# A change to a kernel

A Trainium2 kernel in raw Bass. Each change is traced through the code before it is run; then its result is given, and at the end why.

## The inputs

From the reference program:

~~~python
D_MODEL = 1024
BATCH = 1
SEQ = 256
DEPTH = 2
CHUNK = 64
N_A_LAYERS = DEPTH // 2
N_B_LAYERS = DEPTH - N_A_LAYERS
M_HEADS = 4
M_QK_DIM = D_MODEL // (2 * M_HEADS)
M_V_DIM = D_MODEL // M_HEADS
M_QK_WIDTH = M_HEADS * M_QK_DIM
M_V_WIDTH = M_HEADS * M_V_DIM
M_IN_WIDTH = 2 * M_QK_WIDTH + 2 * M_V_WIDTH + 2 * M_HEADS
GATE_SOFTCAP = 15.0
MH_NORM_EPS = 1e-6
A_HEADS = 16
A_KV_HEADS = 4
A_HEAD_DIM = D_MODEL // A_HEADS
A_GROUP = A_HEADS // A_KV_HEADS
A_KV_WIDTH = A_KV_HEADS * A_HEAD_DIM
WINDOW = 128
WINDOW_CHUNKS = WINDOW // CHUNK
ROPE_THETA = 10000.0
N_EXPERTS = 16
N_GROUPS = 4
EXPERTS_PER_GROUP = N_EXPERTS // N_GROUPS
TOP_K = 2
D_FF_EXPERT = D_MODEL // 2
DN_ALPHA = (2.0 * DEPTH) ** 0.25
DN_BETA = (8.0 * DEPTH) ** -0.25
LN_EPS = 1e-5
kernel_name = 'yoco_mlstm_swa_sink_grouped_moe_deepnorm'
~~~

The reference program's inputs, by name, type and shape:

~~~text
x: float32 [1, 256, 1024]
w_in_a: float32 [1, 1024, 3080]
b_gates_a: float32 [1, 8]
mh_norm_a: float32 [1, 1024]
w_out_a: float32 [1, 1024, 1024]
w_kv_shared: float32 [1024, 512]
w_q_b: float32 [1, 1024, 1024]
sinks_b: float32 [1, 16]
w_out_b: float32 [1, 1024, 1024]
w_router: float32 [1024, 16]
b_router: float32 [16]
w_gu: float32 [2, 16, 1024, 1024]
w_down: float32 [2, 16, 512, 1024]
ln_g: float32 [2, 2, 1024]
ln_b: float32 [2, 2, 1024]
~~~

## The kernel

This version passes the check below. Parts that the changes do not touch are left out, as marked.

~~~python
import concourse.bass as bass
from concourse import mybir
from contextlib import ExitStack
F32 = mybir.dt.float32
I32 = mybir.dt.int32
ACT = mybir.ActivationFunctionType
ALU = mybir.AluOpType
AX_X = mybir.AxisListType.X
SEQ, D = 256, 1024
P = 128
NT = SEQ // P
KC = D // P
HALF = 512
# ... lines 14 to 16 left out
A_HEADS, A_KV, DH, CHUNK = 16, 4, 64, 64
PAIRS = A_HEADS // 2
KV_W = A_KV * DH
EXPERTS, GROUPS, FF = 16, 4, 512
# ... lines 21 to 25 left out
START = 2
U = 4
TURNS = EXPERTS // U
ALPHA = 4.0 ** 0.25
CAP = 15.0
LN_EPS, MH_EPS = 1e-5, 1e-6
LOW = -1.0e30
NG, ND = 4, 2
G_MIX = [0, 20]
# ... lines 35 to 37 left out
def build(nc, x, w_in_a, b_gates_a, mh_norm_a, w_out_a, w_kv_shared, w_q_b, sinks_b, w_out_b,
          w_router, b_router, w_gu, w_down, ln_g, ln_b, rope, out):
    ctx = ExitStack()
    with ctx:
        def sb(name, shape, dt=F32):
            return ctx.enter_context(nc.sbuf_tensor(name, shape, dt))
        def sem(name):
            return ctx.enter_context(nc.semaphore(name))
        big = [sb(f"big{n}", [P, KC, D]) for n in range(NG)]
        small = [sb(f"small{n}", [P, FC, D]) for n in range(ND)]
        ident = sb("ident", [P, P])
# ... lines 49 to 56 left out
        hT = sb("hT", [P, KC, SEQ])
        bufA = sb("bufA", [P, 2048])
        bufB = sb("bufB", [P, 2048])
        bufC = sb("bufC", [P, 1536])
# ... lines 61 to 67 stand in the diff
        w_gate = v_shift[:, :, :].rearrange("p t n -> p (t n)")[:, 0:KC * GW].rearrange("p (k n) -> p k n", k=KC)
        qkT = bufA[:, :].rearrange("p (g n) -> p g n", g=8)
        gate_o = bufA[:, :].rearrange("p (t n) -> p t n", t=NT)
        val = bufB[:, :].rearrange("p (t n) -> p t n", t=NT)
        wts = bufC[:, :].rearrange("p (h n) -> p h n", h=M_HEADS)
        lane = [bufC[0:M_HEADS, n * SEQ:(n + 1) * SEQ] for n in range(6)]
# ... lines 74 to 80 stand in the diff
        probT = [bufA[:, 1024 + n * 512:1024 + (n + 1) * 512] for n in range(2)]
        res = gate_o
        xe = [bufB[:, 0:1024].rearrange("p (k s) -> p k s", k=KC),
              hT[:, 4:8, :].rearrange("p k n -> p (k n)").rearrange("p (k s) -> p k s", k=KC)]
# ... lines 85 to 89 left out
        heT = bufC[:, 1280:1536]
        spill_w = hT[:, 0:4, :].rearrange("p k n -> p (k n)")
        r_logit = st[:, 0:32]
        r_prob = st[:, 32:64].rearrange("p (t e) -> p t e", t=NT)
# ... lines 94 to 99 stand in the diff
        oh = ro[:, 2, :].rearrange("p (t e) -> p t e", t=NT)
        pos = sb("pos", [P, EXPERTS, NT])
        gate = sb("gate", [P, EXPERTS, NT])
        extra_f = sb("extra_f", [P, 4])
        extra = sb("extra", [P, 1], I32)
        ln = st[:, 0:40].rearrange("p (t n) -> p t n", t=NT)
        pb = [ctx.enter_context(nc.psum_tensor(f"pb{n}", [P, HALF], F32)) for n in range(8)]
        big_in = [[sem(f"big_in{n}_{q}") for q in range(4)] for n in range(NG)]
        small_in = [[sem(f"small_in{n}_{q}") for q in range(2)] for n in range(ND)]
        x_in = [sem(f"x_in{t}") for t in range(NT)]
        gates_w_in, params_in = sem("gates_w_in"), sem("params_in")
        gate_zero = sem("gate_zero")
        consts = sem("consts")
        turned = sem("turned")
        hT_dve, hT_act = sem("hT_dve"), sem("hT_act")
        qk_done, qk_sb = sem("qk_done"), sem("qk_sb")
        gates_done, gates_read = sem("gates_done"), sem("gates_read")
        v_done, v_sb = sem("v_done"), sem("v_sb")
        lanes_ready = sem("lanes_ready")
        small_T, small_sb = sem("small_T"), sem("small_sb")
        m_bcast, s_done = sem("m_bcast"), sem("s_done")
        w_arg, w_exp, w_masked, p_ready = sem("w_arg"), sem("w_exp"), sem("w_masked"), sem("p_ready")
        o_done, o_sb, mh_bcast = sem("o_done"), sem("o_sb"), sem("mh_bcast")
        den_done, den_inv = sem("den_done"), sem("den_inv")
        num_done, sq_done, hn_ready = sem("num_done"), sem("sq_done"), sem("hn_ready")
# ... lines 125 to 130 stand in the diff
        x_got, x_sb = sem("x_got"), sem("x_sb")
        gu_done, silu_done, he_ready = sem("gu_done"), sem("silu_done"), sem("he_ready")
        heT_done, heT_sb, back_sb = sem("heT_done"), sem("heT_sb"), sem("back_sb")
        mh_used, num_sb, std_ready, rms_in, rms_std, gated = (
            sem("mh_used"), sem("num_sb"), sem("std_ready"), sem("rms_in"), sem("rms_std"), sem("gated"))
        inv_ready = sem("inv_ready")
# ... lines 137 to 143 stand in the diff
        sc_done, mx_ready, e_done, es_done, pn_ready, pT_done, pT_sb, pv_done, outT_sb = (
            sem("sc_done"), sem("mx_ready"), sem("e_done"), sem("es_done"), sem("pn_ready"), sem("pT_done"),
            sem("pT_sb"), sem("pv_done"), sem("outT_sb"))
        shift_zero = sem("shift_zero")
        dch, ach = sem("dch"), sem("ach")
        stored = sem("stored")
# ... lines 150 to 154 left out
        SCB = [[[0, 1], [4, 5]], [[2, 3], [6, 7]]]
        SC_ORDER = [(t, par, jj) for t in range(NT) for jj in range(2) for par in range(2)]
        @block.sync
        def _(sp):
            def load_big(n, src):
                buf, sems, _ = big_at(n)
                v = src.rearrange("(k p) n -> p k n", p=P)
                for q in range(4):
                    sp.dma_start(buf[:, 2 * q:2 * q + 2, :], v[:, 2 * q:2 * q + 2, :]).then_inc(sems[q], 16)
            def load_small(n, src):
                buf, sems, _ = small_at(n)
                v = src.rearrange("(k p) n -> p k n", p=P)
                for q in range(2):
                    sp.dma_start(buf[:, 2 * q:2 * q + 2, :], v[:, 2 * q:2 * q + 2, :]).then_inc(sems[q], 16)
            for t in range(NT):
                sp.dma_start(h[:, t, :], x[0, t * P:(t + 1) * P, :]).then_inc(x_in[t], 16)
# ... lines 171 to 178 left out
            for l in range(2):
# ... lines 180 to 185 left out
                if l == 0:
                    load_dn(0)
                    load_dn(1)
                    sp.wait_ge(qk_done, 8)
                    load_gu(0)
                    sp.wait_ge(v_done, 4)
                    load_gu(1)
                    sp.wait_ge(o_done, 4)
                    load_gu(2)
                    sp.wait_ge(mix_done, 4)
                    load_gu(3)
                else:
                    sp.wait_ge(y_done, DONE - 1)
# ... lines 199 to 201 left out
                    for q in range(2):
                        sp.dma_start(bv[:, 4 * q:4 * q + 4, :], v[:, 4 * q:4 * q + 4, :]).then_inc(sems[q], 16)
                    sp.wait_ge(gu_done, DONE)
# ... lines 205 to 208 left out
                    sp.wait_ge(y_done, DONE)
                    load_dn(0)
                    sp.wait_ge(q_done, 4)
                    load_gu(2)
                    sp.wait_ge(qT_done, 4)
                    load_dn(1)
                    sp.wait_ge(mix_done, 12)
                    load_gu(3)
                def next_gu(e, i=0):
                    sp.wait_ge(gu_done, i * U + (DONE + e - 3))
                    load_gu(i * U + e, e)
                def next_dn(e, i=0):
                    sp.wait_ge(y_done, i * U + (DONE + e - 1))
# ... lines 222 to 234 left out
                for e in range(e + 1, EXPERTS):
                    next_dn(e)
                s = ov[l]
# ... lines 238 to 244 stand in the diff
                            for k in range(KC + FC):
                                sp.wait_ge(s["w_used"], n0 + (k + START))
                                src = (w_gu[l, bass.ds(e, 1), k * P:(k + 1) * P, :] if k < KC else
# ... lines 248 to 256 stand in the diff
            nc.gpsimd.memset(ident[:, :], 0.0).then_inc(consts, 1)
            nc.gpsimd.memset(zero[:, :], 0.0).then_inc(consts, 1)
            pool.wait_ge(consts, 3)
            nc.gpsimd.affine_select(out=ident[:, :], in_=ident[:, :], compare_op=ALU.not_equal, fill=1.0, base=0,
# ... lines 261 to 272 left out
            for hd in range(M_HEADS):
                pool.wait_ge(w_exp, hd + 1)
                for blk in range(2):
                    d = wts[:, hd, 256 * blk:256 * blk + P]
                    nc.gpsimd.tensor_tensor(d, d, tri[:, :], ALU.mult).then_inc(w_masked, 1)
            for n in range(8):
# ... lines 279 to 281 left out
                nc.gpsimd.tensor_tensor(p3, p3, st[:, o + 16:o + 20].rearrange("p (s o) -> p s o", o=1).to_broadcast([P, 4, P]),
                                        ALU.mult).then_inc(pn_ready, 1)
        NCONST = 7 + (USED < SLOTS)
        @block.tensor
        def _(pe):
            mm = nc.tensor.matmul
# ... lines 288 to 290 left out
            def turn(src, n, t, j, bank0):
                for kk in range(4):
                    k = 4 * j + kk
# ... lines 294 to 299 stand in the diff
            def project(n, t, c, bank, done):
                w = big_at(n)[0]
                for k in range(KC):
                    if t == 0 and c == 0 and k % 2 == 0:
                        wait_big(n, k // 2)
                    last = mm(pb[bank][:, :], hT[:, k, t * P:(t + 1) * P], w[:, k, c * HALF:(c + 1) * HALF],
                              start=k == 0, stop=k == KC - 1)
                last.then_inc(done, 1)
# ... lines 308 to 361 left out
            for t in range(NT):
                for hd in range(M_HEADS):
                    c = t * M_HEADS + hd
                    for s in range(t + 1):
                        lo = (s + t) * P
                        last = mm(pb[7][:, c:c + 1], wts[:, hd, lo:lo + P], ones[:, 0:1], start=s == 0, stop=s == t)
            last.then_inc(den_done, 1)
            for hd in range(M_HEADS):
                for t in range(NT):
                    for s in range(t + 1):
                        lo = (s + t) * P
# ... lines 373 to 379 stand in the diff
                last = bcast_row(bank, 8, c)
            last.then_inc(mh_bcast, 1)
            pe.wait_ge(w_arg, 2 * M_HEADS)
            project(2, 1, 0, 5, o_done)
# ... lines 384 to 389 left out
            for c in range(2):
                project(3, 0, c, c, mix_done)
            pe.wait_ge(gated, 2)
            for j in range(2):
# ... lines 394 to 412 stand in the diff
                       skip_group_check=True)
                pe.wait_ge(chosen, l + 1)
                mm(pb[1][:, 0:16], tri[:, :], oh[:, 0, :], start=True, stop=True)
                mm(pb[1][:, 16:32], ones[:, 0:1].to_broadcast([P, P]), oh[:, 0, :], start=True, stop=False)
# ... lines 417 to 430 stand in the diff
                            last.then_inc(x_got, 1)
                def gate_up(u, i, E0, P0):
                    n = G_EXP[l] + u
                    w = big_at(n)[0]
                    pe.wait_ge(he_ready, E0 + u)
                    for k in range(KC):
                        if k % 2 == 0:
                            wait_big(n, k // 2, i)
                        if u % 2 == 0 and k % 4 == 0:
                            pe.wait_ge(x_sb, (P0 + u // 2) * 2 + (k // 4 + 1 - START))
# ... lines 441 to 446 left out
                def inner_T(u, E0, P0):
                    pe.wait_ge(he_ready, E0 + (u + 1))
                    pe.wait_ge(heT_sb, E0 + u)
                    if u % 2:
                        pe.wait_ge(pickg_ready, P0 + (u // 2 + 1))
                    else:
                        pe.wait_ge(back_sb, P0 + u // 2)
# ... lines 454 to 477 left out
                def scatter(m, E0, P0, last_one):
                    pe.wait_ge(y_sb, (E0 + 2 * m) * 2 + (4 - START))
                    pe.wait_ge(back_sb, P0 + (m + 1))
                    for t in range(NT):
                        for c in range(2):
                            ins = mm(pb[4 + 2 * t + c][:, :], back[:, t * P:(t + 1) * P],
                                     ye[:, c * HALF:(c + 1) * HALF], start=False, stop=last_one,
                                     skip_group_check=True)
                            if last_one:
                                ins.then_inc(mix_done, 1)
                def one_turn(i, first, final):
                    E0 = EXPERTS * l + i * U + START
                    P0 = PAIRS_E * l + i * 2 + START
                    for m in range(2):
# ... lines 492 to 506 left out
                        elif not (final and m == 0):
                            gather(m + 2, P0, range(4))
                        down(b, i, E0)
                        if over:
                            pe.wait_ge(back_sb, P0 + (m + 1))
# ... lines 512 to 518 stand in the diff
                with pe.Fori(1, TURNS - 1) as i:
                    one_turn(i, False, False)
                one_turn(TURNS - 1, False, True)
                overflow(l)
                bcast_row(2, 4 + 2 * l + 1, 1).then_inc(ln_rows, 1)
            def overflow(l):
# ... lines 525 to 531 stand in the diff
                            pe.wait_ge(s["pick"], n + 1)
                            for half in range(2):
                                if half:
# ... lines 535 to 542 left out
                            for k in range(KC):
                                pe.wait_ge(s["w_in"], (n * (KC + FC) + (k + 1)) * 16)
# ... lines 545 to 559 left out
                            for kk in range(FC):
                                pe.wait_ge(s["w_in"], (n * (KC + FC) + (KC + kk + 1)) * 16)
                                hf, jj = kk // 2, kk % 2
# ... lines 563 to 575 left out
                    bcast_row(0, 2 * l + 1, 1)
                    bcast_row(3, 4 + 2 * l + 1, 0)
            def big_zero(b):
# ... lines 579 to 587 stand in the diff
                wait_hT(3, t)
                for k in range(KC):
                    if t == 0 and k % 4 == 0:
# ... lines 591 to 596 left out
            for g in range(A_KV):
                for t in range(NT):
                    c = (g % 2) * SEQ + t * P
                    last = nc.tensor.transpose(pb[4 + g // 2][:, c:c + P],
                                               kdup[:, t, g, :, :].rearrange("p d n -> p (d n)"), ident[:, :])
                if g % 2:
                    last.then_inc(kT_done, 1)
            def turn_q(t):
# ... lines 605 to 631 stand in the diff
                    t, par, jj = SC_ORDER[n]
                    pe.wait_ge(pn_ready, n + 1)
                    for s in range(4):
# ... lines 635 to 652 stand in the diff
            project(G_MIX[1], 1, 0, 2, q_done)
            attend(0)
            project(G_MIX[1], 1, 1, 3, q_done)
# ... lines 656 to 658 left out
            wo = G_MIX[1] + 1
            pe.wait_ge(outT_sb, 2)
            project(wo, 0, 0, 0, mix_done)
            attend(4)
            project(wo, 0, 1, 1, mix_done)
# ... lines 664 to 671 stand in the diff
            A = nc.scalar.activation
            n_ach = [0]
            def link(ins):
                n_ach[0] += 1
                ins.then_inc(ach, 1)
                act.wait_ge(ach, n_ach[0])
# ... lines 678 to 685 left out
            def take_hT(n, t, bank0):
                act.wait_ge(turned, 4 * n + 2 * t + 2)
                A(hT[:, 4:8, t * P:(t + 1) * P], pb[bank0 + 2 * t + 1][:, :].rearrange("p (k n) -> p k n", k=4),
                  ACT.Copy).then_inc(hT_act, 1)
            def ln_std_part(n, t):
                act.wait_ge(ln_std_in, NT * n + t + 1)
                A(ln[:, t, 15:16], ln[:, t, 14:15], ACT.Sqrt).then_inc(ln_std, 1)
            for t in range(NT):
                take_hT(0, t, 4)
            act.dma_start(rows[0:4, :], ln_g.rearrange("l w n -> (l w) n")).then_inc(params_in, 16)
            act.dma_start(rows[4:8, :], ln_b.rearrange("l w n -> (l w) n")).then_inc(params_in, 16)
# ... lines 697 to 703 stand in the diff
                act.wait_ge(qk_done, 2 * (g // 2) + 2)
                A(qkT[:, g, :], pb[g // 2][:, (g % 2) * SEQ:(g % 2 + 1) * SEQ], ACT.Copy,
# ... lines 706 to 708 left out
            A(tanh_rows, pb[4][0:GW, 0:SEQ], ACT.Tanh, bias=b_gate[:, 0:1], scale=1.0 / CAP).then_inc(gates_read, 1)
            act.wait_ge(gates_read, 1)
            link(A(lane[2], tanh_rows[32:GW, :], ACT.Exp, scale=-CAP))
            A(lane[2], lane[2], ACT.Ln, bias=ones[0:M_HEADS, 0:1]).then_inc(a2d, 1)
            for n, bank in enumerate((5, 6, 7, 4)):
                act.wait_ge(v_done, n + 1)
                A(val[:, n // 2, (n % 2) * HALF:(n % 2 + 1) * HALF], pb[bank][:, :], ACT.Copy).then_inc(v_sb, 1)
            act.wait_ge(d2a, 2)
            A(st[:, 8:16], st[:, 8:16], ACT.Exp).then_inc(a2d, 1)
            for hd in range(M_HEADS):
                act.wait_ge(w_arg, 2 * hd + 2)
                A(wts[:, hd, :], wts[:, hd, :], ACT.Exp).then_inc(w_exp, 1)
            def o_gate(n, bank):
                act.wait_ge(o_done, n + 1)
                A(gate_o[:, n // 2, (n % 2) * HALF:(n % 2 + 1) * HALF], pb[bank][:, :], ACT.Sigmoid).then_inc(o_sb, 1)
# ... lines 724 to 727 left out
            for hd in range(M_HEADS):
                act.wait_ge(num_done, hd + 1)
                for t in range(NT):
                    c = t * M_HEADS + hd
                    A(wts[:, hd, t * P:t * P + M_V], pb[hd][:, t * M_V:(t + 1) * M_V], ACT.Square,
                      scale=st[:, 16 + c:17 + c], accum_out=st[:, 24 + c:25 + c]).then_inc(sq_done, 1)
                    act.wait_ge(sq_done, hd * 2 + t + 1)
            act.wait_ge(rms_in, 1)
            A(st[:, 32:40], st[:, 32:40], ACT.Sqrt).then_inc(rms_std, 1)
            act.wait_ge(std_ready, 1)
            for t in range(NT):
                for hd in range(M_HEADS):
                    c = 40 + t * M_HEADS + hd
                    A(val[:, t, hd * M_V:(hd + 1) * M_V], pb[hd][:, t * M_V:(t + 1) * M_V], ACT.Copy,
                      scale=st[:, c:c + 1]).then_inc(num_sb, 1)
            o_gate(2, 5)
# ... lines 744 to 759 stand in the diff
                    act.wait_ge(y_done, E0 + (u + 1))
                    A(ye[p:p + 64, HALF:2 * HALF], pb[2][64:128, :], ACT.Copy).then_inc(y_sb, 1)
                def silu(u, E0):
                    act.wait_ge(gu_done, E0 + (u + 1))
                    A(act_g[u % 2], pb[0][:, 0:256], ACT.Silu).then_inc(silu_done, 1)
                def one_turn(i, final):
                    E0 = EXPERTS * l + i * U + START
                    P0 = EXPERTS // 2 * l + i * 2 + START
                    for m in range(2):
# ... lines 769 to 771 left out
                        if not over:
                            take_x(m + 1, P0, 1)
                            silu(2 * m + 2, E0)
                            if not final:
                                take_x(m + 2, P0, 0)
# ... lines 777 to 783 stand in the diff
                    one_turn(i, False)
                one_turn(TURNS - 1, True)
                s = ov[l]
                rounds = act.value_load(extra[0:1, 0:1], min_val=0, max_val=3)
                with act.If(rounds > 0):
                    with act.Fori(0, rounds) as j:
                        with act.Fori(0, EXPERTS) as e:
                            n = j * EXPERTS + e
                            for half in range(2):
                                act.wait_ge(s["x"], n * 2 + (half + 1))
                                A(xe[0][:, 4 * half:4 * half + 4, :].rearrange("p k s -> p (k s)"), pb[1][:, :], ACT.Copy
                                  ).then_inc(s["xs"], 1)
                            act.wait_ge(s["w_used"], n * (KC + FC) + (KC + START))
                            A(act_g[0], pb[0][:, 0:256], ACT.Silu).then_inc(s["silu"], 1)
# ... lines 798 to 803 left out
            for t in range(NT):
# ... lines 805 to 808 left out
                A(v_shift[64:128, t, :], pb[t][0:64, KV_W:2 * KV_W], ACT.Copy).then_inc(v_split, 1)
            for b in range(2):
                act.wait_ge(kT_done, b + 1)
                A(kT[:, 2 * b:2 * b + 2, :].rearrange("p g n -> p (g n)"), pb[4 + b][:, :], ACT.Copy).then_inc(kT_sb, 1)
# ... lines 813 to 820 stand in the diff
                act.wait_ge(mx_ready, n + 1)
                if n >= 2:
# ... lines 823 to 828 left out
                A(st[:, o + 8:o + 12], st[:, o + 8:o + 12], ACT.Exp).then_inc(e_done, 1)
            take_qT(0)
            for n in range(4):
                exps(n)
# ... lines 833 to 840 stand in the diff
            V = nc.vector
            n_dch = [0]
            def link(ins):
                n_dch[0] += 1
                ins.then_inc(dch, 1)
                dve.wait_ge(dch, n_dch[0])
            def take_hT(n, t, bank0):
                dve.wait_ge(turned, 4 * n + 2 * t + 1)
                V.tensor_copy(hT[:, 0:4, t * P:(t + 1) * P], pb[bank0 + 2 * t][:, :].rearrange("p (k n) -> p k n", k=4)
                              ).then_inc(hT_dve, 1)
            def ln_sum(n, t, src, bank0):
# ... lines 852 to 864 stand in the diff
                for c in range(2):
                    cc = slice(c * HALF, (c + 1) * HALF)
                    V.scalar_tensor_tensor(out=src[:, t, cc], in0=src[:, t, cc], scalar=ln[:, t, 12:13],
                                           in1=pb[g_banks[c]][:, :], op0=ALU.subtract, op1=ALU.mult)
                dve.wait_ge(ln_std, NT * n + t + 1)
# ... lines 870 to 878 stand in the diff
                take_hT(0, t, 4)
            dve.wait_ge(gates_w_in, 64)
            V.tensor_scalar(b_gate[:, :], b_gate[:, :], 1.0 / CAP, None, ALU.mult).then_inc(d2a, 1)
# ... lines 882 to 887 left out
            V.tensor_tensor(lane[5], lane[1], lane[2], ALU.subtract).then_inc(lanes_ready, 1)
            dve.wait_ge(small_T, 1)
            link(V.tensor_copy(st[:, 0:8], pb[4][:, 0:8]))
            V.tensor_scalar(st[:, 8:16], pb[4][:, 8:16], 88.0, None, ALU.min).then_inc(d2a, 1)
# ... lines 892 to 894 left out
            for hd in range(M_HEADS):
                mb = pb[5 + hd // 2][:, (hd % 2) * SEQ:(hd % 2 + 1) * SEQ]
                V.tensor_scalar(wts[:, hd, 0:SEQ], mb, st[:, hd:hd + 1], 0.0, ALU.add, ALU.min).then_inc(w_arg, 1)
                V.tensor_scalar(wts[:, hd, SEQ:SEQ + P], mb[:, P:SEQ], st[:, 4 + hd:5 + hd], 0.0, ALU.add, ALU.min
                                ).then_inc(w_arg, 1)
            for hd in range(M_HEADS):
                dve.wait_ge(s_done, hd + 1)
                dve.wait_ge(w_masked, 2 * hd + 2)
                V.tensor_tensor(wts[:, hd, :], wts[:, hd, :], pb[hd][:, 0:SEQ + P], ALU.mult).then_inc(p_ready, 1)
# ... lines 904 to 909 left out
            V.reciprocal(st[:, 16:24], st[:, 40:48]).then_inc(den_inv, 1)
            dve.wait_ge(sq_done, 8)
            V.tensor_scalar(st[:, 32:40], st[:, 24:32], 1.0 / M_V, MH_EPS, ALU.mult, ALU.add).then_inc(rms_in, 1)
            dve.wait_ge(rms_std, 1)
            link(V.reciprocal(st[:, 40:48], st[:, 32:40]))
            V.tensor_tensor(st[:, 40:48], st[:, 40:48], st[:, 16:24], ALU.mult).then_inc(std_ready, 1)
            dve.wait_ge(mh_bcast, 1)
            for t in range(NT):
                for c, bank in ((0, 7), (1, 4)):
                    cc = slice(c * HALF, (c + 1) * HALF)
                    dve.wait_ge(o_sb, 2 * t + c + 1)
                    dve.wait_ge(num_sb, M_HEADS * (t + 1))
                    link(V.tensor_tensor(gate_o[:, t, cc], gate_o[:, t, cc], pb[bank][:, :], ALU.mult))
                    ins = V.tensor_tensor(val[:, t, cc], val[:, t, cc], gate_o[:, t, cc], ALU.mult)
                ins.then_inc(gated, 1)
                take_hT(1, t, 0)
# ... lines 926 to 939 stand in the diff
                link(V.reciprocal(r_s[:, 4:6], r_s[:, 2:4]))
                link(V.tensor_tensor(r_prob, lg, b3(r_s[:, 4:6], 16), ALU.mult))
                link(V.tensor_tensor(r_sel, r_prob, b_rt[:, :].rearrange("p (o e) -> p o e", o=1).to_broadcast([P, NT, 16]), ALU.add))
                s4 = st[:, 64:96].rearrange("p (q a b) -> p q a b", a=2, b=2)
                hi = r_logit[:, 0:16].rearrange("p (q a) -> p q a", a=2)
                lo = r_logit[:, 16:32].rearrange("p (q a) -> p q a", a=2)
# ... lines 946 to 969 left out
                V.tensor_tensor(oh, oh1, oh2, ALU.add).then_inc(chosen, 1)
# ... lines 971 to 980 left out
            def count_rounds(l):
# ... lines 982 to 985 left out
                V.tensor_copy(extra[:, :], extra_f[:, 1:2]).then_inc(lists, 1)
# ... lines 987 to 993 left out
            def experts(l):
                def one_turn(i, final):
                    E0 = EXPERTS * l + i * U + START
                    P0 = EXPERTS // 2 * l + i * 2 + START
                    for m in range(2):
# ... lines 999 to 1001 left out
                        if not final:
                            dve.wait_ge(x_got, (P0 + m) * 2 + (2 - START))
                            dve.wait_ge(pickg_ready, P0 + (m + 1))
# ... lines 1005 to 1012 left out
                def times_up(u, E0):
                    dve.wait_ge(silu_done, E0 + (u + 1))
                    V.tensor_tensor(act_g[u % 2], act_g[u % 2], pb[0][:, 256:512], ALU.mult).then_inc(he_ready, 1)
# ... lines 1016 to 1020 left out
                def take_y(u, E0):
                    p = (u % 2) * 64
                    dve.wait_ge(y_done, E0 + (u + 1))
                    V.tensor_copy(ye[p:p + 64, 0:HALF], pb[2][0:64, :]).then_inc(y_sb, 1)
# ... lines 1025 to 1038 left out
            def overflow(l):
                s = ov[l]
                rounds = dve.value_load(extra[0:1, 0:1], min_val=0, max_val=3)
                with dve.If(rounds > 0):
                    with dve.Fori(0, rounds) as j:
                        V.tensor_scalar(pos[:, :, :], pos[:, :, :], float(USED), None, ALU.subtract).then_inc(s["dve"], 1)
                        with dve.Fori(0, EXPERTS) as e:
# ... lines 1046 to 1051 left out
                            V.tensor_tensor(act_g[0], act_g[0], pb[0][:, 256:512], ALU.mult).then_inc(s["he"], 1)
# ... lines 1053 to 1055 left out
                            dve.wait_ge(s["w_used"], n * (KC + FC) + (KC + FC + START))
                            V.tensor_copy(ye[0:64, 0:HALF], pb[2][0:64, :])
                            V.tensor_copy(ye[0:64, HALF:2 * HALF], pb[2][64:128, :]).then_inc(s["ys"], 1)
                            dve.wait_ge(s["z"], n + 1)
                            dve.wait_ge(s["zs"], n * 4 + START)
                            for t in range(NT):
                                for c in range(2):
                                    cc = slice(c * HALF, (c + 1) * HALF)
# ... lines 1064 to 1073 stand in the diff
                    ln_sum(2 * l + 1, t, res, 4)
                overflow(l)
                for t in range(NT):
# ... lines 1077 to 1100 left out
                       ).then_inc(q_rotd, 1)
            inv = float(DH) ** -0.5
            def soft_in(n):
# ... lines 1104 to 1118 stand in the diff
                link(V.tensor_tensor(st[:, o:o + 4], st[:, o + 8:o + 12], st[:, o + 12:o + 16], ALU.add))
                V.reciprocal(st[:, o + 16:o + 20], st[:, o:o + 4]).then_inc(inv_ready, 1)
            def soft_T(n):
                t, par, jj = SC_ORDER[n]
                dve.wait_ge(pT_done, n + 1)
# ... lines 1124 to 1130 stand in the diff
                rotate_q(0, c)
            for n0 in (0, 4):
                for n in range(n0, n0 + 4):
                    soft_in(n)
                for nn in (n0, n0 + 2):
# ... lines 1136 to 1139 left out
                    if n0 == 0:
                        rotate_q(1, nn // 2)
                    take_out(nn + 1)
# ... lines 1143 to 1148 stand in the diff
def kernel(**inputs):
    import numpy as _np
    import concourse.bacc as _bacc
# ... lines 1152 to 1168 left out
~~~

## The check

Each version is built for the chip and then run in the instruction-level simulator with its race detector on. The run must end, and the outputs must be finite and agree with the reference within bounds. A version can fail by a data race, a semaphore race, a deadlock, NaN or inf, wrong values, a read of memory that it has not written, or a refusal by the build. The simulator fills memory that was never written with NaN and refuses most reads of bytes that still belong to an earlier tile.

## Change 1, to the kernel above

~~~diff
--- before.py
+++ after.py
@@ -61,7 +61,7 @@
         v_shift = sb("v_shift", [P, NT, KV_W])
         w_rt = sb("w_rt", [P, KC, EXPERTS])
         b_rt = sb("b_rt", [P, EXPERTS])
-        sink = sb("sink", [P, A_HEADS])
+        sink = sb("sink", [P, A_HEADS // 2])
         b_gate = sb("b_gate", [GW, 1])
         cs = sb("cs", [P, NT, DH])
         st = sb("st", [P, 160])
@@ -74,7 +74,7 @@
         tanh_rows = bufC[0:GW, 0:SEQ]
         kdup = bufB[:, 0:1024].rearrange("p (t g d n) -> p t g d n", t=NT, g=A_KV, d=2)
         q_rot = [bufA[:, 0:1024], small[D_KV % ND][:, 0, :]]
-        qT = bufB[:, :].rearrange("p (j n) -> p j n", j=PAIRS)
+        qT = bufB[:, :].rearrange("p (g c r q) -> p g c r q", g=A_KV, c=SEQ // CHUNK, r=2)
         kT = bufC[:, 0:1024].rearrange("p (g n) -> p g n", g=A_KV)
         v_tok = bufC[:, 1024:1536].rearrange("p (t n) -> p t n", t=NT)
         prob = [bufA[:, n * 512:(n + 1) * 512] for n in range(2)]
@@ -94,6 +94,7 @@
         r_sel = st[:, 64:96].rearrange("p (t e) -> p t e", t=NT)
         r_a = st[:, 96:128].rearrange("p (t e) -> p t e", t=NT)
         r_s = st[:, 128:160]
+        lgT = bufC[0:EXPERTS, 0:SEQ]
         ro = bufC[:, 1280:1376].rearrange("p (a n) -> p a n", a=3)
         oh1 = ro[:, 0, :].rearrange("p (t e) -> p t e", t=NT)
         oh2 = ro[:, 1, :].rearrange("p (t e) -> p t e", t=NT)
@@ -125,6 +126,7 @@
         a2d, d2a = sem("a2d"), sem("d2a")
         mix_done = sem("mix_done")
         ln_rows, ln_std_in, ln_std, ln_ready = sem("ln_rows"), sem("ln_std_in"), sem("ln_std"), sem("ln_ready")
+        lgT_done, lgT_sb = sem("lgT_done"), sem("lgT_sb")
         logits, rt_exp_in, rt_exp, chosen, placed, lists = (
             sem("logits"), sem("rt_exp_in"), sem("rt_exp"), sem("chosen"), sem("placed"), sem("lists"))
         pick_ready, pickg_ready = sem("pick_ready"), sem("pickg_ready")
@@ -137,7 +139,6 @@
         y_done, y_sb = sem("y_done"), sem("y_sb")
         ov = [{n: sem(f"ov{l}_{n}") for n in ("w_in", "w_used", "pick", "x", "xs", "gu", "silu", "he", "t",
                                                "ts", "y", "ys", "z", "zs", "dve")} for l in range(2)]
-        res_ready, mix_res = sem("res_ready"), sem("mix_res")
         kv_done, v_split, k_rot, q_done, q_rotd, kT_done, kT_sb, qT_done, qT_sb, q_moved = (
             sem("kv_done"), sem("v_split"), sem("k_rot"), sem("q_done"), sem("q_rotd"), sem("kT_done"),
             sem("kT_sb"), sem("qT_done"), sem("qT_sb"), sem("q_moved"))
@@ -238,7 +239,7 @@
                 sp.wait_ge(lists, l + 1)
                 rounds = sp.value_load(extra[0:1, 0:1], min_val=0, max_val=3)
                 with sp.If(rounds > 0):
-                    sp.wait_ge(res_ready, 4 * (l + 1))
+                    sp.wait_ge(s["dve"], 1)
                     with sp.Fori(0, rounds) as j:
                         with sp.Fori(0, EXPERTS) as e:
                             n0 = (j * EXPERTS + e) * (KC + FC)
@@ -248,9 +249,11 @@
                                        w_down[l, bass.ds(e, 1), (k - KC) * P:(k - KC + 1) * P, :])
                                 sp.dma_start(spill_w, src.rearrange("a p n -> (a p) n")).then_inc(s["w_in"], 16)
             for t in range(NT):
-                sp.wait_ge(ln_ready, 3 * NT + t + 1)
-                sp.dma_start(out[0, t * P:(t + 1) * P, :], h[:, t, :]).then_inc(stored, 16)
-            sp.wait_ge(stored, 16 * NT)
+                for c in range(2):
+                    sp.wait_ge(ln_ready, 2 * (3 * NT + t) + c + 1)
+                    sp.dma_start(out[0, t * P:(t + 1) * P, c * HALF:(c + 1) * HALF],
+                                 h[:, t, c * HALF:(c + 1) * HALF]).then_inc(stored, 16)
+            sp.wait_ge(stored, 16 * 2 * NT)
         @block.gpsimd
         def _(pool):
             nc.gpsimd.memset(ones[:, :], 1.0).then_inc(consts, 1)
@@ -294,6 +297,10 @@
                     last = nc.tensor.transpose(pb[bank0 + 2 * t + j][:, kk * P:(kk + 1) * P],
                                                src[:, t, k * P:(k + 1) * P], ident[:, :])
                 last.then_inc(turned, 1)
+            def turn_h(n, ln_no, t, bank0):
+                for j in range(2):
+                    pe.wait_ge(ln_ready, 2 * (NT * ln_no + t) + j + 1)
+                    turn(h, n, t, j, bank0)
             def wait_hT(n, t):
                 pe.wait_ge(hT_dve, 2 * n + t + 1)
                 pe.wait_ge(hT_act, 2 * n + t + 1)
@@ -373,7 +380,7 @@
                         last = mm(pb[hd][:, t * M_V:(t + 1) * M_V], wts[:, hd, lo:lo + P],
                                   val[:, s, hd * M_V:(hd + 1) * M_V], start=s == 0, stop=s == t)
                 last.then_inc(num_done, 1)
-            pe.wait_ge(params_in, 16 * 8)
+            pe.wait_ge(params_in, 16 * 9)
             pe.wait_ge(o_sb, 2)
             pe.wait_ge(den_inv, 1)
             for c, bank in ((0, 7), (1, 4)):
@@ -394,19 +401,24 @@
                 turn(val, 1, 1, j, 0)
             ln_bcast(0, 0, 4, 6)
             wait_hT(1, 1)
-            for c in range(2):
-                project(3, 1, c, 2 + c, mix_done)
+            project(3, 1, 0, 2, mix_done)
+            turn_h(2, 0, 0, 0)
+            project(3, 1, 1, 3, mix_done)
             PAIRS_E = EXPERTS // 2
             def moe(l):
                 for t in range(NT):
-                    pe.wait_ge(ln_ready, 2 * NT * l + t + 1)
-                    for j in range(2):
-                        turn(h, 2 + 2 * l, t, j, 0)
-                for t in range(NT):
+                    if t:
+                        turn_h(2 + 2 * l, 2 * l, t, 0)
                     wait_hT(2 + 2 * l, t)
                     for k in range(KC):
-                        last = mm(pb[0][:, t * EXPERTS:(t + 1) * EXPERTS], hT[:, k, t * P:(t + 1) * P],
-                                  w_rt[:, k, :], start=k == 0, stop=k == KC - 1)
+                        last = mm(pb[2 * t][0:EXPERTS, 0:P], w_rt[:, k, :], hT[:, k, t * P:(t + 1) * P],
+                                  start=k == 0, stop=k == KC - 1)
+                    last.then_inc(lgT_done, 1)
+                    if t:
+                        for tt in range(NT):
+                            pe.wait_ge(lgT_sb, NT * l + tt + 1)
+                            last = nc.tensor.transpose(pb[1][:, tt * EXPERTS:(tt + 1) * EXPERTS],
+                                                       lgT[:, tt * P:(tt + 1) * P], ident[0:EXPERTS, 0:EXPERTS])
                 last.then_inc(logits, 1)
                 for b in range(4):
                     mm(pb[4 + b][:, :], zero[:, 0:1].to_broadcast([P, P]), big_zero(b), start=True, stop=False,
@@ -417,14 +429,14 @@
                 mm(pb[1][:, 16:32], tri[:, :], oh[:, 1, :], start=False, stop=True)
                 mm(pb[1][:, 32:48], ones[:, 0:1].to_broadcast([P, P]), oh[:, 0, :], start=True, stop=False)
                 mm(pb[1][:, 32:48], ones[:, 0:1].to_broadcast([P, P]), oh[:, 1, :], start=False, stop=True).then_inc(placed, 1)
-                def gather(m, P0, ks):
+                def gather(m, P0, ks, bank=1):
                     for k in ks:
                         if k == 0:
                             pe.wait_ge(pick_ready, P0 + (m + 1))
-                        if k % 4 == 0:
+                        if k % 4 == 0 and bank == 1:
                             pe.wait_ge(x_sb, (P0 + m) * 2 + (k // 4 - START))
                         for t in range(NT):
-                            last = mm(pb[1][:, (k % 4) * P:(k % 4 + 1) * P], h[:, t, k * P:(k + 1) * P],
+                            last = mm(pb[bank][:, (k % 4) * P:(k % 4 + 1) * P], h[:, t, k * P:(k + 1) * P],
                                       pick[m % 2][:, t, :, :].rearrange("p e s -> p (e s)"),
                                       start=t == 0, stop=t == NT - 1)
                         if k % 4 == 3:
@@ -512,7 +524,8 @@
                             bcast_row(3, 4 + 2 * l + 1, 0)
                             scatter(m, E0, P0, True)
                 P1, E1 = PAIRS_E * l + START, EXPERTS * l + START
-                gather(0, P1, range(KC))
+                gather(0, P1, range(4))
+                gather(0, P1, range(4, KC), bank=3)
                 gate_up(0, 0, E1, P1)
                 gather(1, P1, range(4))
                 one_turn(0, True, False)
@@ -525,7 +538,7 @@
                 s = ov[l]
                 rounds = pe.value_load(extra[0:1, 0:1], min_val=0, max_val=3)
                 with pe.If(rounds > 0):
-                    pe.wait_ge(res_ready, 4 * (l + 1))
+                    pe.wait_ge(s["dve"], 1)
                     with pe.Fori(0, rounds) as j:
                         with pe.Fori(0, EXPERTS) as e:
                             n = j * EXPERTS + e
@@ -579,9 +592,7 @@
                 return zero[:, 0:1].to_broadcast([P, HALF])
             moe(0)
             for t in range(NT):
-                pe.wait_ge(ln_ready, NT + t + 1)
-                for j in range(2):
-                    turn(h, 3, t, j, 4)
+                turn_h(3, 1, t, 4)
             kvw, kvs, kvf = small_at(D_KV)
             kvw = kvw[:, :, :].rearrange("p a (b n) -> p (a b) n", b=2)
             for t in range(NT):
@@ -605,27 +616,27 @@
                 for jj in range(2):
                     pe.wait_ge(q_rotd, 2 * t + jj + 1)
                     if t:
-                        pe.wait_ge(qT_sb, 2)
+                        pe.wait_ge(qT_sb, 4)
                     for n in range(4):
                         j = 4 * jj + n
                         last = nc.tensor.transpose(pb[6 + jj][:, n * P:(n + 1) * P], q_rot[t][:, j * P:(j + 1) * P],
                                                    ident[:, :])
                     last.then_inc(qT_done, 1)
             def score(t):
-                pe.wait_ge(qT_sb, 2 * t + 2)
+                pe.wait_ge(qT_sb, 4 * t + 4)
                 for (tt, par, jj) in SC_ORDER:
                     if tt != t:
                         continue
                     b = SCB[t][par][jj]
-                    for n in range(4):
-                        j = 4 * jj + n
+                    for gg in range(2):
                         for ci in range(2):
-                            c = 2 * t + ci
+                            g, c = 2 * jj + gg, 2 * t + ci
                             lo = max(0, c - 1) * CHUNK
                             hi = (c + 1) * CHUNK
-                            last = mm(pb[b][ci * 64:(ci + 1) * 64, (n + 1) * P - (hi - lo):(n + 1) * P],
-                                      qT[par * 64:(par + 1) * 64, j, c * CHUNK:(c + 1) * CHUNK],
-                                      kT[par * 64:(par + 1) * 64, j // 2, lo:hi], start=True, stop=True)
+                            end = (2 * gg + ci + 1) * P
+                            last = mm(pb[b][:, end - (hi - lo):end],
+                                      qT[par * 64:(par + 1) * 64, g, c, :, :].rearrange("p r q -> p (r q)"),
+                                      kT[par * 64:(par + 1) * 64, g, lo:hi], start=True, stop=True)
                     last.then_inc(sc_done, 1)
             def attend(n0):
                 for n in (n0, n0 + 1):
@@ -635,18 +646,18 @@
                         last = nc.tensor.transpose(pb[SCB[t][par][jj]][:, s * P:(s + 1) * P],
                                                    prob[n % 2][:, s * P:(s + 1) * P], ident[:, :])
                     last.then_inc(pT_done, 1)
-                for n in (n0, n0 + 1):
-                    t, par, jj = SC_ORDER[n]
-                    pe.wait_ge(pT_sb, n + 1)
-                    pv = probT[n % 2].rearrange("p (s q) -> p s q", s=4)
-                    o = pb[SCB[t][0][jj]][par * 64:(par + 1) * 64, :].rearrange("p (s q) -> p s q", s=4)
-                    for gg in range(2):
-                        g = 2 * jj + gg
-                        for ci in range(2):
+                pe.wait_ge(pT_sb, n0 + 2)
+                for gg in range(2):
+                    for ci in range(2):
+                        for n in (n0, n0 + 1):
+                            t, par, jj = SC_ORDER[n]
+                            o = pb[SCB[t][0][jj]][par * 64:(par + 1) * 64, :].rearrange("p (s q) -> p s q", s=4)
                             vw = v_tok if ci else v_shift
+                            g, slot = 2 * jj + gg, 2 * gg + ci
                             last = mm(o[:, 2 * gg:2 * gg + 2, ci * 64:(ci + 1) * 64], vw[:, t, g * DH:(g + 1) * DH],
-                                      pv[:, 2 * gg:2 * gg + 2, ci * 64:(ci + 1) * 64], start=True, stop=True)
-                    last.then_inc(pv_done, 1)
+                                      probT[n % 2][:, slot * P:(slot + 1) * P].rearrange("p (r q) -> p r q", r=2),
+                                      start=True, stop=True)
+                last.then_inc(pv_done, 1)
             turn_q(0)
             pe.wait_ge(kT_sb, 2)
             score(0)
@@ -664,8 +675,9 @@
             attend(6)
             ln_bcast(1, 0, 4, 6)
             pe.wait_ge(outT_sb, 4)
-            for c in range(2):
-                project(wo, 1, c, 2 + c, mix_done)
+            project(wo, 1, 0, 2, mix_done)
+            turn_h(4, 2, 0, 0)
+            project(wo, 1, 1, 3, mix_done)
             moe(1)
         @block.scalar
         def _(act):
@@ -697,7 +709,10 @@
             act.dma_start(rows[8:9, :], mh_norm_a).then_inc(params_in, 16)
             act.dma_start(w_rt[:, :, :], w_router.rearrange("(k p) n -> p k n", p=P)).then_inc(params_in, 16)
             act.dma_start(b_rt[:, :], b_router.rearrange("(a n) -> a n", a=1).to_broadcast([P, EXPERTS])).then_inc(params_in, 16)
-            act.dma_start(sink[:, :], sinks_b.to_broadcast([P, A_HEADS])).then_inc(params_in, 16)
+            for r in range(2):
+                act.dma_start(sink[64 * r:64 * r + 64, :].rearrange("p (g a) -> p g a", a=2),
+                              sinks_b.rearrange("o (g r a) -> r o g a", r=2, a=2)[r].to_broadcast([64, A_KV, 2])
+                              ).then_inc(params_in, 16)
             for a in range(2):
                 act.dma_start(cs[:, :, a * 32:(a + 1) * 32], rope[a].rearrange("(t p) n -> p t n", p=P)).then_inc(params_in, 16)
             for g in range(8):
@@ -744,16 +759,20 @@
             take_hT(1, 0, 0)
             o_gate(3, 6)
             take_hT(1, 1, 0)
-            for t in range(NT):
-                ln_std_part(0, t)
+            ln_std_part(0, 0)
+            take_hT(2, 0, 0)
+            ln_std_part(0, 1)
             def moe(l):
                 for t in range(NT):
-                    take_hT(2 + 2 * l, t, 0)
+                    if t:
+                        take_hT(2 + 2 * l, t, 0)
+                    act.wait_ge(lgT_done, NT * l + t + 1)
+                    A(lgT[:, t * P:(t + 1) * P], pb[2 * t][0:EXPERTS, 0:P], ACT.Copy).then_inc(lgT_sb, 1)
                 act.wait_ge(rt_exp_in, l + 1)
                 A(r_logit, r_logit, ACT.Exp).then_inc(rt_exp, 1)
-                def take_x(m, P0, half):
+                def take_x(m, P0, half, bank=1):
                     act.wait_ge(x_got, (P0 + m) * 2 + (half + 1 - START))
-                    A(xe[m % 2][:, 4 * half:4 * half + 4, :].rearrange("p k s -> p (k s)"), pb[1][:, :], ACT.Copy
+                    A(xe[m % 2][:, 4 * half:4 * half + 4, :].rearrange("p k s -> p (k s)"), pb[bank][:, :], ACT.Copy
                       ).then_inc(x_sb, 1)
                 def take_y(u, E0):
                     p = (u % 2) * 64
@@ -777,7 +796,7 @@
                         take_y(2 * m + 1, E0)
                 P1, E1 = EXPERTS // 2 * l + START, EXPERTS * l + START
                 for half in range(2):
-                    take_x(0, P1, half)
+                    take_x(0, P1, half, bank=1 + 2 * half)
                 silu(0, E1)
                 take_x(1, P1, 0)
                 with act.Fori(0, TURNS - 1) as i:
@@ -813,8 +832,10 @@
             def take_qT(t):
                 for jj in range(2):
                     act.wait_ge(qT_done, 2 * t + jj + 1)
-                    A(qT[:, 4 * jj:4 * jj + 4, t * P:(t + 1) * P], pb[6 + jj][:, :].rearrange("p (j n) -> p j n", j=4),
-                      ACT.Copy).then_inc(qT_sb, 1)
+                    for ci in range(2):
+                        A(qT[:, 2 * jj:2 * jj + 2, 2 * t + ci, :, :],
+                          pb[6 + jj][:, :].rearrange("p (g r c q) -> p g r c q", g=2, r=2, c=2)[:, :, :, ci, :],
+                          ACT.Copy).then_inc(qT_sb, 1)
             def exps(n):
                 t, par, jj = SC_ORDER[n]
                 b = SCB[t][par][jj]
@@ -833,8 +854,9 @@
             take_qT(1)
             for n in range(4, 8):
                 exps(n)
-            for t in range(NT):
-                ln_std_part(2, t)
+            ln_std_part(2, 0)
+            take_hT(4, 0, 0)
+            ln_std_part(2, 1)
             moe(1)
         @block.vector
         def _(dve):
@@ -852,13 +874,10 @@
                 for c in range(2):
                     dve.wait_ge(mix_done, 4 * n + 2 * t + c + 1)
                     cc = slice(c * HALF, (c + 1) * HALF)
-                    V.scalar_tensor_tensor(out=src[:, t, cc], in0=h[:, t, cc], scalar=ALPHA,
-                                           in1=pb[bank0 + 2 * t + c][:, :], op0=ALU.mult, op1=ALU.add
-                                           ).then_inc(res_ready if n % 2 else mix_res, 1)
+                    link(V.scalar_tensor_tensor(out=src[:, t, cc], in0=h[:, t, cc], scalar=ALPHA,
+                                                in1=pb[bank0 + 2 * t + c][:, :], op0=ALU.mult, op1=ALU.add))
+                    link(V.bn_stats(ln[:, t, 6 * c:6 * c + 6], src[:, t, cc]))
             def ln_tile(n, t, src, g_banks, b_banks):
-                dve.wait_ge(res_ready if n % 2 else mix_res, 4 * (n // 2) + 2 * t + 2)
-                for c in range(2):
-                    link(V.bn_stats(ln[:, t, 6 * c:6 * c + 6], src[:, t, c * HALF:(c + 1) * HALF]))
                 link(V.bn_aggr(ln[:, t, 12:14], ln[:, t, 0:12]))
                 V.tensor_scalar(ln[:, t, 14:15], ln[:, t, 13:14], LN_EPS, None, ALU.add).then_inc(ln_std_in, 1)
                 dve.wait_ge(ln_rows, n + 1)
@@ -870,9 +889,8 @@
                 link(V.reciprocal(ln[:, t, 16:17], ln[:, t, 15:16]))
                 for c in range(2):
                     cc = slice(c * HALF, (c + 1) * HALF)
-                    ins = V.scalar_tensor_tensor(out=h[:, t, cc], in0=src[:, t, cc], scalar=ln[:, t, 16:17],
-                                                 in1=pb[b_banks[c]][:, :], op0=ALU.mult, op1=ALU.add)
-                ins.then_inc(ln_ready, 1)
+                    V.scalar_tensor_tensor(out=h[:, t, cc], in0=src[:, t, cc], scalar=ln[:, t, 16:17],
+                                           in1=pb[b_banks[c]][:, :], op0=ALU.mult, op1=ALU.add).then_inc(ln_ready, 1)
             for first in (pick_ready, pickg_ready, he_ready, heT_sb, back_sb, y_sb, ov[0]["zs"], ov[1]["zs"]):
                 dve.sem_inc(first, START)
             for t in range(NT):
@@ -926,14 +944,15 @@
             for t in range(NT):
                 ln_sum(0, t, h, 0)
                 ln_tile(0, t, h, (4, 5), (6, 7))
+                take_hT(2, t, 0)
             def route(l):
                 def b3(ap, n):
                     return ap.rearrange("p (t o) -> p t o", o=1).to_broadcast([P, NT, n])
                 lg = r_logit.rearrange("p (t e) -> p t e", t=NT)
                 dve.wait_ge(logits, l + 1)
-                dve.wait_ge(params_in, 16 * 8)
-                link(V.reduce_max(r_s[:, 0:2], pb[0][:, 0:32].rearrange("p (t e) -> p t e", t=NT), AX_X))
-                V.tensor_tensor(lg, pb[0][:, 0:32].rearrange("p (t e) -> p t e", t=NT), b3(r_s[:, 0:2], 16),
+                dve.wait_ge(params_in, 16 * 9)
+                link(V.reduce_max(r_s[:, 0:2], pb[1][:, 0:32].rearrange("p (t e) -> p t e", t=NT), AX_X))
+                V.tensor_tensor(lg, pb[1][:, 0:32].rearrange("p (t e) -> p t e", t=NT), b3(r_s[:, 0:2], 16),
                                 ALU.subtract).then_inc(rt_exp_in, 1)
                 dve.wait_ge(rt_exp, l + 1)
                 link(V.reduce_sum(r_s[:, 2:4], lg, AX_X))
@@ -1064,10 +1083,10 @@
                                     V.tensor_tensor(res[:, t, cc], res[:, t, cc], pb[4 + 2 * t + c][:, :], ALU.add
                                                     ).then_inc(s["zs"], 1)
                     dve.wait_ge(s["zs"], rounds * (EXPERTS * 4) + START)
-                    V.tensor_copy(extra_f[:, 3:4], extra_f[:, 1:2])
+                    for t in range(NT):
+                        for c in range(2):
+                            link(V.bn_stats(ln[:, t, 6 * c:6 * c + 6], res[:, t, c * HALF:(c + 1) * HALF]))
             def moe(l):
-                for t in range(NT):
-                    take_hT(2 + 2 * l, t, 0)
                 route(l)
                 experts(l)
                 for t in range(NT):
@@ -1104,15 +1123,16 @@
                 t, par, jj = SC_ORDER[n]
                 b = SCB[t][par][jj]
                 o = 20 * (n % 4)
-                sk = sink[:, 8 * jj + par:8 * jj + 8:2]
+                sk = sink[:, :].rearrange("p (g a) -> p g a", a=2)[:, 2 * jj:2 * jj + 2, par:par + 1].to_broadcast([P, 2, 2])
+                gc = lambda i: st[:, o + i:o + i + 4].rearrange("p (g c) -> p g c", g=2)
                 dve.wait_ge(sc_done, n + 1)
                 pr = pb[b][:, :].rearrange("p (s k) -> p s k", s=4)
                 if t == 0:
-                    link(V.memset(pr[0:64, :, 0:64], LOW))
+                    link(V.memset(pb[b][:, :].rearrange("p (g c k) -> p g c k", g=2, c=2)[:, :, 0, 0:64], LOW))
                 link(V.reduce_max(st[:, o:o + 4], pr, AX_X))
-                link(V.scalar_tensor_tensor(out=st[:, o:o + 4], in0=st[:, o:o + 4], scalar=inv, in1=sk, op0=ALU.mult, op1=ALU.max))
+                link(V.scalar_tensor_tensor(out=gc(0), in0=gc(0), scalar=inv, in1=sk, op0=ALU.mult, op1=ALU.max))
                 V.tensor_scalar(st[:, o + 4:o + 8], st[:, o:o + 4], -1.0, None, ALU.mult)
-                V.tensor_tensor(st[:, o + 8:o + 12], sk, st[:, o:o + 4], ALU.subtract).then_inc(mx_ready, 1)
+                V.tensor_tensor(gc(8), sk, gc(0), ALU.subtract).then_inc(mx_ready, 1)
             def soft_out(n):
                 o = 20 * (n % 4)
                 dve.wait_ge(e_done, 5 * (n + 1))
@@ -1124,7 +1144,7 @@
                 V.tensor_copy(probT[n % 2], pb[SCB[t][par][jj]][:, :]).then_inc(pT_sb, 1)
             def take_out(n):
                 t, _, jj = SC_ORDER[n]
-                dve.wait_ge(pv_done, n + 1)
+                dve.wait_ge(pv_done, (n + 1) // 2)
                 V.tensor_copy(hT[:, 4 * jj:4 * jj + 4, t * P:(t + 1) * P],
                               pb[SCB[t][0][jj]][:, :].rearrange("p (j n) -> p j n", j=4)).then_inc(outT_sb, 1)
             for c in range(2):
@@ -1143,6 +1163,7 @@
             for t in range(NT):
                 ln_sum(2, t, h, 0)
                 ln_tile(2, t, h, (4, 5), (6, 7))
+                take_hT(4, t, 0)
             moe(1)
 _INS = ['x', 'w_in_a', 'b_gates_a', 'mh_norm_a', 'w_out_a', 'w_kv_shared', 'w_q_b', 'sinks_b', 'w_out_b',
         'w_router', 'b_router', 'w_gu', 'w_down', 'ln_g', 'ln_b']
~~~

### Trace

1. Hunks in order.
 - `sink` becomes [P, 8] and `qT` is re-viewed as (g c r q) on bufB. `lgT` = bufC[0:16, 0:256] with `lgT_done`/`lgT_sb` is new, and `res_ready`/`mix_res` go.
 - SP: the overflow wait becomes `s["dve"]`, and the output stores are halved.
 - PE: `turn_h` is added and the params count is 9. Router logits are computed transposed (banks 0, 2) and turned into bank 1. The first gather uses bank 3, and score and PV are regrouped.
 - ACT: `sink` is loaded by two DMAs, `take_hT(2,0,0)` and `take_hT(4,0,0)` move earlier, `take_x` takes a bank, and `take_qT` is split.
 - DVE: `ln_sum` links its add and `bn_stats`, `ln_tile` increments `ln_ready` per half, overflow redoes `bn_stats` through `link`, and sink, mask and `pv_done` change.

2. Does `params_in` reach 16*9? The DMAs are rows 2, mh_norm 1, w_rt 1, b_rt 1, sink 2, cs 2, which make 9. Both printed waits use 9.

3. Is the sink order right? The old head index is `8*jj+par` step 2, so head = 4g+2r+par. The new DMA reads `o (g r a)` for each r into partitions 64r..64r+63, and `sk` picks a=par for g=2jj, 2jj+1, broadcast over ci. Slots are 2gg+ci, matching `gc`.

4. Do `qT` and score agree? Sizes are 4*4*2*64 = 2048. `take_qT` reads bank 6+jj as (g r c q) at ci and writes [g, 2t+ci, r, q], four increments per t, and waits of 4 and 4t+4 match. The score output has 128 partitions (r q) and slot end (2gg+ci+1)*128. At c=0 only the last 64 columns are written, and the memset fills `[:, :, 0, 0:64]` for both gg. Row halves par 0 and 1 go to different SCB banks.

5. PV: does a write meet an unread transpose in the same bank? `pe.wait_ge(pT_sb, n0 + 2)` covers both copies. Outputs o[par half, 2gg+r, ci*64..] are disjoint with `start=True`, so nothing accumulates. `pv_done` is one per attend, and `take_out` of n = 1,3,5,7 waits 1,2,3,4. Matmuls complete in program order, as the Trainium skill's TensorE page states, so one increment on the last covers both heads.

6. Early turn, layer 0: can it circle? PE does project t=1 c=0, then `turn_h(2,0,0,0)` waits `ln_ready` 1 and 2. DVE makes those after mix_done 2 and ln_rows 1, both issued earlier by PE, with ln_std from ACT's `ln_std_part(0,0)`. DVE then waits turned 9 and ACT turned 10; PE supplies both after 8 earlier turns. PE continues with c=1, giving mix_done 4. No circle arises. Banks 0 and 1 were read before `ln_ready`, and hT columns of t=0 are free after the t=0 projections.

7. Router: t=0 logits go to bank 0 after `wait_hT(2,0)`, and t=1 goes to bank 2 after `wait_hT(2,1)`. The transposes into bank 1 wait `lgT_sb` 1 and 2, and ACT had read bank 1 before `wait_hT(2,0)`. Is bufC free? In layer 0 wts is finished through num_done and sq_done. In layer 1 kT is read by score before `mx_ready`, which ACT waited on. That closes it.

8. Gather in bank 3: ACT reads its old transpose before `wait_hT(2,1)`. `take_x(0, P1, 1)` uses bank 1+2 = 3. `gate_up(0)` at k=4 waits x_sb ≥ 2·P0, that is 4 with P0=2, so both copies are done before bank 3 is used later. Initial increments on x_sb and x_got are in lines left out.

9. Stores: `ln_ready` runs 13, 14 for t=0 and 15, 16 for t=1, and four stores give stored = 64. These agree.

10. Overflow start: does `s["dve"] >= 1` stand in for `res_ready`? Its first printed increment, on `pos`, comes after DVE's `ln_sum`, whose adds are linked. PE and SP wait only inside their own If, where rounds ≥ 1. The order is kept.

11. `link` inside overflow. DVE's `link` does `n_dch[0] += 1`, `ins.then_inc(dch, 1)`, `dve.wait_ge(dch, n_dch[0])`; the number is counted by Python while the kernel is built. The added `link(V.bn_stats(...))` stands in the body of `with dve.If(rounds > 0):`, at the indentation of `dve.wait_ge(s["zs"], ...)`. Two t by two c add 4 to the count once per call of `overflow`. The removed `V.tensor_copy(extra_f...)` touched no such counter.

12. Is the count made up when the branch is skipped? Let the count be N after `ln_sum(1,1)`. The build sets N+4 in the If. Next, `ln_tile` runs `link(V.bn_aggr(...))`, built as wait dch ≥ N+5. With rounds = 0 the four increments never run, dch reaches N+1, and DVE stands there. No Else appears between the If and `def moe`, and the printed increments of `dch` all come through `link`.

13. Can rounds be 0? `rounds` is read with min_val 0. There are 256 tokens with TOP_K 2, so 512 picks over 16 experts, a mean of 32, while each expert has 64 rows (`ye[p:p + 64]`). USED itself is on a left-out line. Overflow is thus the rare path, and either layer without it is enough to stop. With rounds ≥ 1 in both layers the counts would agree.

14. Consequence in layer 0: DVE stalls at its first link after the skipped If, `ln_ready` stays at 4, PE's `turn_h(3,1,0,4)` waits for 5, and ACT and SP follow.

15. Weighing: steps 2 to 10 close. The fault in 11 to 14 depends on the routing data, not on the schedule, and the usual case takes it. The forecast is a hang on `dch` after the first MoE layer; the remaining doubt is whether both layers overflow.

Verdict before the run: it deadlocks (chance of passing: 7 in 100).

### Result

The version deadlocked.

~~~text
DeadlockException: Deadlock detected!
simulate(): machine quiescent with 61 timeline(s) still parked — deadlock:
  core 0 I-2077: parked on SemWait { wait: SyncWait { sync_type: semaphore, id: 158, ant_name: Some("ln_ready"), wait_mode: sem_ge_imm, wait_value: Some(5), wait_reg: None }, receive_overhead_ns: 29 }
  core 0 I-3528: parked on SemWait
~~~

## Trying a fix

Steps 11 to 14 found it: `link(V.bn_stats(...))` inside `dve.If(rounds > 0)` raises DVE's build-time count by 4 even when the branch is skipped. The parked wait, `ln_ready` ≥ 5, is PE's in `turn_h(3, 1, 0, 4)`; the message is cut before any `dch` wait. The repair can count these four inside the branch: `s["zs"]` does.

~~~diff
--- before.py
+++ after.py
@@ -1086,5 +1086,6 @@
                     for t in range(NT):
                         for c in range(2):
-                            link(V.bn_stats(ln[:, t, 6 * c:6 * c + 6], res[:, t, c * HALF:(c + 1) * HALF]))
+                            V.bn_stats(ln[:, t, 6 * c:6 * c + 6], res[:, t, c * HALF:(c + 1) * HALF]).then_inc(s["zs"], 1)
+                    dve.wait_ge(s["zs"], rounds * (EXPERTS * 4) + (START + 2 * NT))
             def moe(l):
                 route(l)
~~~

With the branch skipped, `dch` and its count agree again, so `bn_aggr` runs and `ln_ready` passes 4. With it taken, the new wait covers four more increments, which follow the wait for `rounds * 64 + START` and so reach none of its counted ones early. The risk is a second fault in the second layer, never reached so far: the regrouped scores, the split `take_qT` or the early turn. Steps 3 to 6 support those, so passing is likely. Chance of passing: 85 in 100.

The patched version passed the check.

The run confirms that the wait on `ln_ready` is passed and the second layer ends; the patched version was not run on a chip. The patch cures the fault and gives up no part of the change: one wait after the four `bn_stats` replaces four. If `rounds` was 0 in both layers, which is likely, the new increments and their wait never executed, so that count rests on the code, and any wait of PE on `s["zs"]` would stand on a left-out line. The printed lines show no other `link` inside an If.

## Why change 1 failed

The rule comes from the code: a build-time count that is waited on after a branch must not include increments made in that branch, unless the path that skips it makes as many. Counting inside the branch was thus one repair, not the only one. Before the change the `bn_stats` links stood in `ln_tile`, outside the If, so Python's count and the executed increments were the same whatever `rounds` was.

A chip would hang too on inputs that leave `rounds` at 0 in either layer; the Trainium skill's page on debugging hangs lists unsatisfiable semaphore waits as a cause.

The trace in hindsight. The forecast before the run was right; steps 11 and 12 decided it, and step 14's 4 and 5 recount correctly.

One loose line in step 1: "The first gather uses bank 3". `gather(0, P1, range(4))` keeps bank 1, and only `range(4, KC)` has `bank=3`; step 8 uses it correctly. Steps 2 and 9 recount correctly: nine `params_in` increments, `ln_ready` 13 to 16, 64 for `stored`.

Step 8 rests on unseen initial increments of `x_sb`, and step 13 on an unseen `USED`. The result likely settles the latter's doubt: layer 0 had no overflow. The patched version leaves the lines of steps 2 to 10 unchanged, and it passed; the waits of step 10 stand inside an If that was likely not taken.

To carry over. When a helper that counts its semaphore waits in Python is newly called inside a run-time If, check the next wait with the branch skipped; a count used only inside that branch avoids the mismatch. Here it is formed from the run-time value because `s["zs"]` also counts the rounds.
